# A change to a kernel

A Trainium2 kernel in raw Bass. Each change is traced through the code before it is run; then its result is given, and at the end why.

## The inputs

From the reference program:

~~~python
D_MODEL = 1024
BATCH = 1
SEQ = 256
DEPTH = 1
CHUNK = 64
D_SSM = D_MODEL // 2
SSM_GROUP = 16
N_GROUPS = D_SSM // SSM_GROUP
STATE = 64
N_HEADS = 8
HEAD_DIM = 64
D_ATTN = N_HEADS * HEAD_DIM
D_IN = D_SSM + 3 * D_ATTN
D_FF = 4 * D_MODEL
Q_BLOCK = 128
EPS = 1e-6
DT_MIN = 1e-3
DT_MAX = 1e-1
DEPTH_2 = 2
MLA_HEADS = 8
MLA_NOPE = 64
MLA_ROPE = 32
MLA_V = 64
MLA_Q_RANK = 256
MLA_KV_RANK = 128
NSA_HEADS = 8
NSA_KV_HEADS = 2
NSA_HPG = NSA_HEADS // NSA_KV_HEADS
NSA_HD = 64
NSA_ROT = NSA_HD // 4
L_CMP = 32
S_CMP = 16
CMP_HIDDEN = 128
L_SLC = 64
N_SEL = 16
WINDOW = 512
ROPE_THETA = 500000.0
D_FF_2 = 2816
ALPHA = (2 * DEPTH_2) ** 0.25
BETA = (8 * DEPTH_2) ** -0.25
LN_EPS = 1e-5
RMS_EPS = 1e-6
NEG = -1e30
BIG = 1e30
SPLITS = (MLA_Q_RANK, MLA_KV_RANK, MLA_ROPE, NSA_HEADS * NSA_HD, 6 * NSA_KV_HEADS * NSA_HD, 3 * NSA_HEADS, D_MODEL, D_MODEL)
D_IN_2 = sum(SPLITS)
_drawn_inputs = setup_inputs
def setup_inputs(seed=0):
    out = dict(first_inputs(seed))
    for name, value in second_inputs(seed + 1).items():
        if name != "x":
            out[name + "_2"] = value
    return out
def setup_inputs(seed=0):
    import zlib
    import numpy as np
    out = dict(_drawn_inputs(seed))
    spreads = {}
    factors = {'norm_mix': 5.144,
     'A_re': 64.0,
     'A_im': 3.159,
     'log_dt': 3.368,
     'B_re': 4.492,
     'B_im': 4.495,
     'C_re': 4.512,
     'C_im': 4.514,
     'b_glu': 8.0,
     'b_gate': 8.0,
     'norm_mlp': 3.25,
     'norm_final': 2.691,
     'q_norm_g_2': 8.0,
     'kv_norm_g_2': 8.0,
     'cmp_pe_k_2': 8.0,
     'cmp_k_w1_2': 3.432,
     'cmp_k_b1_2': 37.444,
     'cmp_k_w2_2': 3.366,
     'cmp_pe_v_2': 6.732,
     'cmp_v_b1_2': 8.0}
    for name, (base, spread) in spreads.items():
        noise = np.random.default_rng([zlib.crc32(name.encode()), seed]).standard_normal(out[name].shape)
        drawn = base * np.exp(spread * noise) if base else spread * noise
        out[name] = __import__('jax').numpy.asarray(drawn.astype(out[name].dtype))
    for name, factor in factors.items():
        out[name] = (out[name] * factor).astype(out[name].dtype)
    return out
~~~

## The kernel

This version passes the check below. Parts that the changes do not touch are left out, as marked.

~~~python
from contextlib import ExitStack
import numpy as np
import concourse.bass as bass
from concourse import mybir
F32 = mybir.dt.float32
F32R = mybir.dt.float32r
BF16 = mybir.dt.bfloat16
ALU = mybir.AluOpType
ACT = mybir.ActivationFunctionType
AX = mybir.AxisListType
P = 128
T = 256
NTT = T // P
D = 1024
KD = D // P
DS = 512
KS = DS // P
HEADS = 8
HD = 64
# ... lines 20 to 24 left out
LAYERS = 2
SLAB = 2048
# ... lines 27 to 33 left out
Q_RANK, KV_RANK, ROPE_M = 256, 128, 32
QK_M = HD + ROPE_M
SCALE_M = QK_M ** -0.5
# ... lines 37 to 39 left out
S_CMP, L_CMP = 16, 32
N_CMP = (T - L_CMP) // S_CMP + 1
KVH = 2
HPG = HEADS // KVH
C_Q, C_KV = 0, Q_RANK
C_QN = C_KV + KV_RANK + ROPE_M
# ... lines 46 to 51 stand in the diff
                     ("b_gate", 16), ("A_re", 16), ("A_im", 16)):
    ROW1[_name] = _n
# ... lines 54 to 66 left out
def shape_tables():
    def rope(rot, rows, at):
# ... lines 69 to 74 left out
        for a in at:
# ... lines 76 to 78 left out
            s[a + half:a + rot] = sin.T
            for r in range(half):
                perm[a + half + r, a + r] = 1.0
                perm[a + r, a + half + r] = 1.0
# ... lines 83 to 88 stand in the diff
    slabs, used, last = [], [0, 0, 0], [1, 2]
    def oldest():
        return 3 - sum(last)
    def add(what, part, slot=None):
        if slot is None:
            slot = oldest()
        slabs.append((what, part, slot, used[slot]))
        used[slot] += 1
        if slot != last[1]:
            last[:] = [last[1], slot]
    where = {}
    def mark(name):
        where[name] = len(slabs)
# ... lines 102 to 136 left out
    for l in range(LAYERS):
        mark(("fa", l))
        ffn("fa", l)
        mark(("in2", l))
        for n in (6, 0, 1, 2, 3, 4, 5):
# ... lines 142 to 150 stand in the diff
        for n in range(8):
            add("gate2", (l, n))
        mark(("proj", l))
        for n, w in enumerate(("proj_m", "proj_n", "proj_m", "proj_n")):
# ... lines 155 to 161 left out
def hybrid_ssm_attention_kernel(nc, a, out):
    slabs, where = plan()
    for n, (_, _, slot, _u) in enumerate(slabs):
# ... lines 165 to 168 left out
    for what, part, slot, _u in slabs:
        total[slot] += num_loads(what, part)
        loads_so_far.append(total[slot])
    with ExitStack() as ctx:
        def sb(name, shape, dt=F32):
            return ctx.enter_context(nc.sbuf_tensor(name, shape, dt))
        def sem(name):
            return ctx.enter_context(nc.semaphore(name))
        banks = ctx.enter_context(nc.psum_tensor("bank", [P, 8, 512], F32))
        bank = [banks[:, i, :] for i in range(8)]
        raw = sb("raw", [P, 3, SLAB])
        wh = sb("wh", [P, 3, SLAB], F32R)
        wl = sb("wl", [P, 3, SLAB], F32R)
# ... lines 182 to 186 left out
        bh = sb("bh", [P, KD, T], F32R)
        bl = sb("bl", [P, KD, T], F32R)
        hh = sb("hh", [P, 2, T], F32R)
        hl = sb("hl", [P, 2, T], F32R)
        ckh = sb("ckh", [P, T], F32R)
        ckl = sb("ckl", [P, T], F32R)
        act_out = sb("act_out", [P, 2, T])
        hid = sb("hid", [P, 2, T])
# ... lines 195 to 197 left out
        late_prod = sb("late_prod", [P, 2, 4, T])
        shared = sb("shared", [P, 4096])
        small = sb("small", [P, 4096])
# ... lines 201 to 204 left out
        cmp_w2 = sb("cmp_w2", [P, LAYERS, 2, 2, HD])
        ident = sb("ident", [P, P])
        identb = sb("identb", [P, P], BF16)
        causal = sb("causal", [P, P], BF16)
        earlier = sb("earlier", [P, P], BF16)
        suffix = sb("suffix", [P, P])
# ... lines 211 to 216 stand in the diff
        kcc = sb("kcc", [P, KVH * N_CMP])
        half_b = sb("half_b", [P, 2 * KD])
# ... lines 219 to 225 left out
        split = [sem(f"split{i}") for i in range(3)]
        used = [sem(f"used{i}") for i in range(3)]
# ... lines 228 to 233 stand in the diff
        tr_ready = sem("tr_ready")
        norm_in = sem("norm_in")
# ... lines 236 to 263 left out
        def two(b):
            return b[:, :].rearrange("p (a t) -> p a t", a=2)
        def chain(eng, count, s, ins):
            count[0] += 1
            ins.then_inc(s, 1)
            eng.wait_ge(s, count[0])
        def slab_view(buf, slot, kt, c):
            return buf[:, slot, 0:kt * c].rearrange("p (k c) -> p k c", c=c)
        def cols(w, c0, c):
            return w[:, bass.ds(c0, c)].rearrange("(k p) c -> p k c", p=P)
        def rows(w, k0, kt):
            return w[bass.ds(k0 * P, kt * P), :].rearrange("(k p) c -> p k c", p=P)
        def slab_loads(what, part, slot):
            def one(w_cols, kt, c):
                return [(slab_view(raw, slot, kt, c), w_cols)]
# ... lines 279 to 299 left out
            if what == "in2":
# ... lines 301 to 313 left out
                v = slab_view(raw, slot, KD, WCOLS)
                return [(v[:, :, j * P:(j + 1) * P], cols(w, C_KVN + (2 + i - 5 + 2 * j) * P, P)) for j in range(2)]
            if what == "uq":
# ... lines 317 to 324 stand in the diff
                return one(cols(a["w_proj_mla_2"][l], i * 512, 512), KS, 512)
            if what == "proj_n":
                v, half = slab_view(raw, slot, KS, 512), HPG * HD
                return [(v[g * HD:(g + 1) * HD], a["w_proj_nsa_2"][l][g * half:(g + 1) * half, bass.ds(i * 512, 512)]
                         .rearrange("(k p) c -> p k c", p=HD)) for g in range(KVH)]
# ... lines 330 to 338 stand in the diff
            if not (isinstance(more, int) and u + more == 0):
                sp.wait_ge(split[slot], more + u)
            for dst, src in slab_loads(what, part, slot):
                sp.dma_start(dst, src).then_inc(raw_full[slot], 16)
        def slab_pieces(buf, n, halves):
            what, part, slot, _u = slabs[n]
            if what == "in2" and part[1] in (2, 3):
                v = slab_view(buf, slot, KD, WCOLS)
# ... lines 347 to 352 stand in the diff
            act.wait_ge(raw_full[slot], more * 16 + 16 * loads_so_far[n])
            if not (isinstance(more, int) and u + more == 0):
                act.wait_ge(used[slot], more + u)
            for src, dst in zip(slab_pieces(raw, n, False), slab_pieces(wh, n, True)):
                ins = act.copy(dst, src)
            ins.then_inc(rounded[slot], 1)
        def dve_split(dve, n, more=0):
            what, part, slot, u = slabs[n]
            dve.wait_ge(rounded[slot], more + u + 1)
            for src, upper, dst in zip(slab_pieces(raw, n, False), slab_pieces(wh, n, True), slab_pieces(wl, n, True)):
                ins = dve.tensor_tensor(dst, src, upper.bitcast(F32), ALU.subtract)
            ins.then_inc(split[slot], 1)
        def act_round_half(act, n, j):
            _w, _p, slot, u = slabs[n]
            if j == 0:
                act.wait_ge(raw_full[slot], 16 * loads_so_far[n])
                act.wait_ge(used[slot], u)
# ... lines 370 to 382 left out
        def pe_slab(pe, n, more=0):
            slot, u = slabs[n][2:]
            pe.wait_ge(split[slot], more + u + 1)
            return slot
        def mm3(pe, o, wa, wb, xa, xb, start, stop, swap=False):
            for n, (w, x) in enumerate(((wa, xa), (wa, xb), (wb, xa))):
                if swap:
                    w, x = x, w
                mm = pe.matmul(o, w, x, start=start and n == 0, stop=stop and n == 2, skip_group_check=True)
            return mm
# ... lines 393 to 845 left out
        def norm_act(act, idx, tb, kt, scale, y, o_h, meanwhile=None):
# ... lines 847 to 871 left out
        def v2(l, name):
            return lambda k: vec2[:, l, ROW2[name] + k:ROW2[name] + k + 1]
        gflat = gates[:, :, :].rearrange("p a t -> p (a t)")
        flat = lambda t: t[:, :, :].rearrange("p a t -> p (a t)")
# ... lines 876 to 897 left out
        mk = lambda *names: [sem(n) for n in names]
# ... lines 899 to 909 left out
        def wait_used(eng, n):
            slot, c = used_by(n)
            eng.wait_ge(used[slot], c)
# ... lines 913 to 1008 left out
        def pool_consts(pool):
            def link(ins):
                chain(pool, pool_n, pool_chain, ins)
            link(pool.memset(ident[:, :], 0.0))
            link(pool.affine_select(out=ident[:, :], in_=ident[:, :], compare_op=ALU.not_equal, fill=1.0, base=0,
                                    pattern=[[-1, P]], channel_multiplier=1))
# ... lines 1015 to 1017 left out
            pool.affine_select(out=suffix[:, :], in_=suffix[:, :], compare_op=ALU.is_ge, fill=0.0, base=0,
                               pattern=[[-1, P]], channel_multiplier=1).then_inc(consts, 1)
            pool.memset(minus1[:, :], -1.0).then_inc(consts, 1)
            link(pool.memset(causal[:, :], 0.0))
            pool.affine_select(out=causal[:, :], in_=causal[:, :], compare_op=ALU.is_ge, fill=NEG, base=0,
                               pattern=[[-1, P]], channel_multiplier=1).then_inc(consts, 1)
            link(pool.memset(earlier[:, :], 0.0))
            pool.affine_select(out=earlier[:, :], in_=earlier[:, :], compare_op=ALU.is_gt, fill=NEG, base=0,
                               pattern=[[1, P]], channel_multiplier=-1).then_inc(consts, 1)
            pool.memset(zero_w[:, :].bitcast(F32), 0.0).then_inc(consts, 1)
            for t, v, f in ((cmask, 0.0, NEG), (cvalid, 1.0, 0.0)):
                link(pool.memset(t[:, :, :], v))
                pool.affine_select(out=t[:, :, :], in_=t[:, :, :], compare_op=ALU.is_ge, fill=f, base=1 - L_CMP,
                                   pattern=[[P, NTT], [-S_CMP, N_CMP]], channel_multiplier=1).then_inc(consts, 1)
# ... lines 1032 to 1037 stand in the diff
                return pool.affine_select(out=v, in_=v, compare_op=ALU.is_gt, fill=0.0, base=0,
                                          pattern=[[0, 2], [1, P]], channel_multiplier=-1)
            for h in range(HEADS):
# ... lines 1041 to 1056 left out
        START_DVE, START_ACT = 2, (2, 2)
# ... lines 1058 to 1695 left out
        cos_n, sin_n, cos_m, sin_m = (tables[:, i * T:(i + 1) * T] for i in range(4))
        perm_n, perm_m = tables[:, 4 * T:4 * T + P], tables[:, 4 * T + P:4 * T + 2 * P]
# ... lines 1698 to 1703 left out
        qm, km = sq, tmp
        cq = small[:, 0:512].rearrange("p (k t) -> p k t", k=2)
        ckv, kpe = small[:, 512:768], small[0:ROPE_M, 768:1024]
        kper = small[0:ROPE_M, 1024:1280]
        gn_f = small[32:56, 768:1024]
        gn = small[:, 1280:1328].rearrange("p (a h c) -> p a h c", a=NTT, c=3)
        rope_raw = [small[:, 1344 + 512 * i:1856 + 512 * i].rearrange("p (a t) -> p a t", a=2) for i in range(2)]
# ... lines 1711 to 1733 stand in the diff
        NS = 2 * (8 - EARLY)
        C0 = 2
# ... lines 1736 to 1759 left out
        def b2_sp(sp, l):
            if l == 0:
                sp.wait_ge(y_done, ST)
# ... lines 1763 to 1768 stand in the diff
                sp_slab(sp, n)
            b2_ffn_sp(sp, l, "fb")
        def pe_perm(pe, l, r):
            n = NROPE * l + r
            pe.wait_ge(lin2[r % 2], 8 * l + RAW_AT[r])
            pe.wait_ge(bank7_free, B7 * l + r + 1)
            if n == 0:
                pe.wait_ge(rope_in, 16)
            w = T if r == 2 else 2 * T
            raw_ = rope_raw[r % 2]
            pe.matmul(bank[7][:, 0:w], perm_n, raw_[:, 0:w // T, :], start=True, stop=True).then_inc(perm_done, 1)
        def pe_scores(pe, l, p):
            if p >= 1:
                pe.wait_ge(exp_done, NU * l + 2 * p)
            pair = [unit(p, e) for e in range(2)]
            for tt in range(NTT):
                c = unit_cols(tt)
                for e, (q_, k_, _v, _h, _w) in enumerate(pair):
                    pe.matmul(bank[e][:, c], q_(slice(tt * P, (tt + 1) * P)), k_(slice(0, (tt + 1) * P)), start=tt == 0, stop=True,
                              skip_group_check=True)
# ... lines 1789 to 1792 left out
        def pe_turn(pe, l, p):
            for e in range(2):
# ... lines 1795 to 1800 left out
                mm.then_inc(t_done, 1)
        def pe_values(pe, l, p):
            pair = [unit(p, e) for e in range(2)]
# ... lines 1804 to 1806 left out
            if first and group > 0:
                pe.wait_ge(o2_taken, 8 * l + group)
            pe.wait_ge(t_taken, NU * l + 2 * p + 2)
# ... lines 1810 to 1813 left out
            for e in range(2):
                mm = pe.matmul(o[e][:, P:T], pair[e][2](1), pt[e][:, T:3 * P], start=False, stop=True, skip_group_check=True)
                if w != 2:
# ... lines 1817 to 1827 stand in the diff
            nj = BIG[("fa", l)]
            ffn_pe(pe, where[("fa", l)], SLABS2, True, SLABS1 + 2 * l * SLABS2, nj)
            n0 = where[("in2", l)]
            first_tokens(pe, n0, 5, nj)
            for i in range(6):
# ... lines 1833 to 1838 left out
                elif i >= 3:
                    pe.wait_ge(lin2[i % 2], 8 * l + (i - 1) // 2)
                slot = slabs[n][2]
                if i != 1:
# ... lines 1843 to 1854 stand in the diff
                    qi, qt = norms[("q", l)]
                    norm_pe(pe, qi, qt, 2)
# ... lines 1857 to 1867 left out
            n = where[("uq", l)]
            slot = pe_slab(pe, n)
            for k in range(2):
# ... lines 1871 to 1932 stand in the diff
                for hp in range(HPG):
                    mm = pe.matmul(o7[:, tt, hp], q_n[:, hp, tt * P:(tt + 1) * P], kcc[:, :].rearrange("p (g c) -> p g c", g=KVH),
                                   start=tt + hp == 0, stop=True, skip_group_check=True)
            mm.then_inc(cs_done, 1)
            pe.wait_ge(m_roped, l + 1)
            pe.wait_ge(km_k, 4 * l + 4)
            pe.wait_ge(km_pe, l + 1)
            for s in range(NP + 2):
                if s < NP:
                    pe_scores(pe, l, s)
                if s < NS:
                    i, j = EARLY + s // 2, 2 * (s % 2)
                    n = where[("gate2", l)] + i
                    if j == 0:
                        pe.wait_ge(lin2[i % 2], 8 * l + 4 + i // 2)
# ... lines 1948 to 1970 stand in the diff
            def free_banks():
                for b in range(2):
                    pe.wait_ge(lin2[b], 8 * (l + 1))
            pe_up(pe, where[("proj", l)], l + 1, lambda: pe.wait_ge(o2_taken, 8 * l + 8), lambda: pe.wait_ge(o2_taken, 8 * l + 4),
# ... lines 1975 to 1977 left out
        def act_exp(act, l, p, e):
            n, i = NU * l + 2 * p + e, 2 * (p % 2) + e
            act.wait_ge(max_done, n + 1)
            if p >= 2:
                act.wait_ge(t_done, n - 3)
# ... lines 1983 to 1986 left out
            mm.then_inc(exp_done, 1)
        def act_turned(act, l, p, e):
            n = NU * l + 2 * p + e
            act.wait_ge(t_done, n + 1)
            if p >= 2:
                act.wait_ge(o_done, n - 3)
            act.copy(probs_t[2 * (p % 2) + e], bank[2 + e][:, 0:ATT]).then_inc(t_taken, 1)
        def group_ends(p):
            return p < HEADS // 2 or (p - HEADS // 2) % 2 == 1
        def act_blocks(act, l, i):
# ... lines 1997 to 2003 stand in the diff
                        ins = act.copy(o[64 * par:64 * par + 64, 8 * half:8 * half + 8, g, :],
                                       src[64 * g:64 * g + 64, par, :, half:half + N_CMP])
            ins.then_inc(x_blocks, 1)
        def act_gates(act, l, i):
            wait_used(act, where[("gate2", l)] + i)
            act.activation(gates[:, 2 * i:2 * i + 2, :], two(bank[4 + i % 2]), ACT.Tanh, scale=0.5).then_inc(lin2[i % 2], 1)
        def b2_act(act, l):
# ... lines 2011 to 2017 left out
            act.copy(vsw, bank[5].rearrange("p (a w d) -> p a w d", a=NTT, w=2)).then_inc(v_read, 1)
            for i in range(6):
                n = n0 + 1 + i
                act_round(act, n + 2)
                if i == 5:
                    act.wait_ge(lin2[0], 8 * l + 3)
# ... lines 2024 to 2027 left out
                if 2 <= r < NROPE:
                    act.wait_ge(rope_done, NROPE * l + r - 1)
                elif r >= 0 and l > 0:
                    act.wait_ge(rope_done, NROPE * l)
                if i == 0:
                    act.copy(cq, two(b)).then_inc(norm_in, 2)
                    idx, tb = norms[("q", l)]
                    norm_squares(act, tb, 2, lambda k: cq[:, k, :])
# ... lines 2036 to 2042 stand in the diff
                elif i in (2, 3):
                    act.activation(rope_raw[r % 2], two(b), ACT.Copy, scale=SCALE_N).then_inc(lin2[i % 2], 1)
# ... lines 2045 to 2047 left out
                elif i == 4:
                    act.copy(rope_raw[r % 2][:, 0, :], b[:, 0:T])
                    act.copy(vc, b[:, T:2 * T]).then_inc(lin2[0], 2)
                else:
                    act.copy(rope_raw[r % 2], two(b)).then_inc(lin2[1], 1)
                    act_blocks(act, l, 0)
            n = where[("uq", l)]
            act_round(act, n + 2)
# ... lines 2056 to 2078 stand in the diff
            act.wait_ge(cs_shift, l + 1)
            act.activation(c_scores, c_scores, ACT.Exp).then_inc(cs_exp, 1)
            for s in range(NP + 2):
# ... lines 2082 to 2091 left out
                if s >= 2 and group_ends(s - 2):
                    act.wait_ge(o_done, NU * l + 2 * (s - 1))
                    act.copy(bh[:, out_group(s - 2), :], bank[6][:, 0:T]).then_inc(o2_half, 1)
# ... lines 2095 to 2106 left out
            else:
                act.activation(affine[:, 0, 1:2], quarter[:, 1:2], ACT.Sqrt)
                for tt in range(NTT):
                    act.wait_ge(tok_stats, 2 * J_LAST + tt + 1)
                    act.activation(affine[:, tt, 0:1], moments[:, tt, 1:2], ACT.Sqrt,
                                   bias=quarter[:, 3:4]).then_inc(tok_root, 1)
# ... lines 2113 to 2142 left out
        def b2_dve(dve, l):
            link = lambda ins: chain(dve, dve_n, dve_chain, ins)
            TT = lambda o, x, y, op: link(dve.tensor_tensor(o, x, y, op))
# ... lines 2146 to 2150 left out
            for i in range(7):
# ... lines 2152 to 2157 left out
                if i == 2:
                    dve.wait_ge(gn_t, l + 1)
                    dve.tensor_scalar(gn.rearrange("p a h c -> p (a h c)"), bank[7][:, 0:NTT * 3 * HEADS], 0.5, 0.5,
                                      ALU.mult, ALU.add).then_inc(bank7_free, 1)
# ... lines 2162 to 2165 left out
                    dve_rope(dve, l, i - 3)
                if i >= 5:
# ... lines 2168 to 2185 stand in the diff
            dve.tensor_tensor(qm[r, :, :], qm[r, :, :], m_sin[r, :, :], ALU.add).then_inc(m_roped, 1)
            dve_split(dve, where[("ukv", l)] + 2)
            dve.wait_ge(w2_done, 2 * l + 1)
            for g in range(KVH):
                r = slice(g * HD, (g + 1) * HD)
# ... lines 2191 to 2202 stand in the diff
            dve_split(dve, where[("gate2", l)] + 3)
            dve.wait_ge(cs_done, l + 1)
            s4 = lambda t_: t_.rearrange("p (a h c) -> p a h c", a=NTT, c=N_CMP)
# ... lines 2206 to 2208 left out
            dve.tensor_tensor(s4(c_scores), s4(bank[7][:, 0:240]), bc4(cmask), ALU.add).then_inc(bank7_free, 1)
            dve.wait_ge(bank7_free, B7 * (l + 1))
            link(dve.tensor_reduce(c_sums[:, 0, :], s3, AX.X, ALU.max))
            dve.tensor_tensor(s3, s3, bc3(c_sums[:, 0, :]), ALU.subtract).then_inc(cs_shift, 1)
            for e in range(2):
                dve_max(dve, l, 0, e)
            dve.wait_ge(cs_exp, l + 1)
# ... lines 2216 to 2220 left out
            dve.tensor_tensor(s4(c_scores), s4(c_scores), bc4(cvalid), ALU.mult).then_inc(cs_ready, 1)
            for s in range(NP + 2):
# ... lines 2223 to 2225 left out
                for e in range(2):
                    if 1 <= s < NS + 1:
# ... lines 2228 to 2237 stand in the diff
                                      ALU.subtract).then_inc(o2_taken, 1)
            for b in range(2):
                dve.wait_ge(lin2[b], 8 * (l + 1))
# ... lines 2241 to 2267 left out
        def sp_output(sp):
            o = out[0].rearrange("(a p) d -> p a d", p=P)
            for n, (tt, half) in enumerate(((0, 0), (0, 1), (1, 0), (1, 1))):
                c = slice(half * 512, (half + 1) * 512)
                sp.wait_ge(out_dve, n + 1)
                sp.dma_start(o[:, tt, c], res_tok[:, tt, c]).then_inc(out_done, 16)
            sp.wait_ge(out_done, 16 * 4)
# ... lines 2275 to 2281 left out
            sp_output(sp)
        @block.gpsimd
# ... lines 2284 to 2289 stand in the diff
            b1_act(act)
            for l in layers:
# ... lines 2292 to 2322 left out
~~~

## The check

Each version is built for the chip and then run in the instruction-level simulator with its race detector on. The run must end, and the outputs must be finite and agree with the reference within bounds. A version can fail by a data race, a semaphore race, a deadlock, NaN or inf, wrong values, a read of memory that it has not written, or a refusal by the build. The simulator fills memory that was never written with NaN and refuses most reads of bytes that still belong to an earlier tile. The race detector takes semaphore waits and drains, with what follows from them, as order. Queue order serves between TensorE's matmuls and transposes, except in the row-tile case below; on another engine it does not order a compute instruction's write after an earlier compute instruction's read, whatever the distance. It also counts as data races, when nothing orders them, two engines on one PSUM bank and 32-partition quadrant, reads included; two matmuls from different row tiles of one tiling mode into one bank and quadrant; and two Pool instructions in which different Q7 cores both read or both write the same 16 partitions, the cores being counted from each operand's start partition. A wait on an engine's compute instruction covers its earlier compute instructions. Most reads of SBUF or PSUM bytes last written under another tensor's name are refused, padding included.

## Change 1, to the kernel above

~~~diff
--- before.py
+++ after.py
@@ -46,6 +46,8 @@
 C_KVN = C_QN + HEADS * HD
 C_GN = C_KVN + 6 * KVH * HD
 C_GM = C_GN + 3 * HEADS
+C_KVG = KV_RANK + ROPE_M + 3 * HEADS
+C_KPR = KV_RANK + HD + ROPE_M
 ROW1 = {}
 _n = 0
 for _name, _rows in (("norm_mix", 8), ("norm_mlp", 8), ("norm_final", 8), ("D_skip", 4), ("b_glu", 4),
@@ -83,6 +85,7 @@
         return c, s, perm
     cn, sn, pn = rope(ROT_N, P, (0, HD))
     cm, sm, pm = rope(ROPE_M, P, (0, HD))
+    sm[QK_M:] = sm[HD:QK_M]
     steps = np.broadcast_to(np.arange(T, dtype=np.float32), (P, T))
     return np.concatenate([cn, sn, cm, sm, pn, pm, steps], axis=1)
 def plan():
@@ -142,9 +145,6 @@
             add("in2", (l, n))
         mark(("uq", l))
         add("uq", (l, 0))
-        mark(("cmp", l))
-        add("cmp_k", (l, 0))
-        add("cmp_v", (l, 0))
         mark(("ukv", l))
         add("ukv", (l, 0))
         mark(("gate2", l))
@@ -211,6 +211,8 @@
         minus1 = sb("minus1", [P, P])
         mean_w = sb("mean_w", [P, P])
         zero_w = sb("zero_w", [P, P], F32R)
+        sum4 = sb("sum4", [P, KVH * N_CMP])
+        own_head = sb("own_head", [P, HPG, KVH])
         cmask = sb("cmask", [P, NTT, N_CMP])
         cvalid = sb("cvalid", [P, NTT, N_CMP])
         cols1 = sb("cols1", [P, 16, 16])
@@ -228,6 +230,8 @@
         dve_chain, act_chain, pool_chain = sem("dve_chain"), sem("act_chain"), sem("pool_chain")
         dve_n, act_n, pool_n = [0], [0], [0]
         consts = sem("consts")
+        cmp_consts = sem("cmp_consts")
+        cmp_in = [sem("cmp_in0"), sem("cmp_in1")]
         vec_in = sem("vec_in")
         x_in = [sem("x_in0"), sem("x_in1")]
         ssm_in = sem("ssm_in")
@@ -317,8 +321,6 @@
                 return one(cols(a["w_uq_2"][l], 0, HEADS * QK_M), 2, HEADS * QK_M)
             if what == "ukv":
                 return one(cols(a["w_ukv_2"][l], 0, 2 * HEADS * HD), 1, 2 * HEADS * HD)
-            if what in ("cmp_k", "cmp_v"):
-                return one(cols(a[what + "_w1_2"][l], 0, P), 16, P)
             if what == "gate2":
                 return one(cols(a["w_in_2"][l], C_GM + i * WCOLS, WCOLS), KD, WCOLS)
             if what == "proj_m":
@@ -330,9 +332,7 @@
             assert what == "out2"
             return one(rows(a["w_out_2"][l], i * 2, 2), 2, D)
         def slab_words(what, part):
-            if what == "in2" and part[1] == 1:
-                return KD * (KV_RANK + ROPE_M + 3 * HEADS)
-            return {"uq": 2 * HEADS * QK_M, "ukv": 2 * HEADS * HD}.get(what, SLAB)
+            return SLAB
         def sp_slab(sp, n, part=None, more=0):
             what, p0, slot, u = slabs[n]
             part = p0 if part is None else part
@@ -347,6 +347,21 @@
                 if halves:
                     return [v.rearrange("p k (h g d) -> p g k h d", g=KVH, d=HD)[:, g] for g in range(KVH)]
                 return [v.rearrange("p k (g h d) -> p g k h d", g=KVH, d=HD)[:, g] for g in range(KVH)]
+            if what == "in2" and part[1] == 1:
+                v = slab_view(buf, slot, KD, C_KPR if halves else C_KVG)
+                if halves:
+                    return [v[:, :, 0:C_KVG], v[:, :, C_KPR - ROPE_M:C_KPR - ROPE_M // 2], v[:, :, C_KPR - ROPE_M // 2:]]
+                return [v, v[:, :, KV_RANK + ROPE_M // 2:KV_RANK + ROPE_M], v[:, :, KV_RANK:KV_RANK + ROPE_M // 2]]
+            if what == "uq":
+                v = slab_view(buf, slot, 2 * HEADS, P if halves else QK_M)
+                if halves:
+                    return [v[:, :, 0:QK_M], v[:, :, QK_M:QK_M + ROPE_M // 2], v[:, :, QK_M + ROPE_M // 2:]]
+                return [v, v[:, :, HD + ROPE_M // 2:QK_M], v[:, :, HD:HD + ROPE_M // 2]]
+            if what == "ukv":
+                v = buf[:, slot, 0:2 * HEADS * HD]
+                if halves:
+                    return [v.rearrange("p (a h d) -> p a h d", a=2, d=HD)]
+                return [v.rearrange("p (h a d) -> p a h d", a=2, d=HD)]
             return [buf[:, slot, 0:slab_words(what, part)]]
         def act_round(act, n, more=0):
             what, part, slot, u = slabs[n]
@@ -1032,6 +1047,18 @@
         def pool_zeros(pool):
             for t in b_diag + c_t + [kcc[:, :]]:
                 pool.memset(t, 0.0).then_inc(zeroed, 1)
+        def pool_cmp_consts(pool):
+            def link(ins):
+                chain(pool, pool_n, pool_chain, ins)
+            link(pool.memset(sum4[:, :], 0.0))
+            for j in range(4):
+                link(pool.affine_select(out=sum4[:, :], in_=sum4[:, :], compare_op=ALU.not_equal, fill=1.0, base=-32 * j,
+                                        pattern=[[-1, KVH * N_CMP]], channel_multiplier=1))
+            link(pool.memset(own_head[:, :, :], 1.0))
+            link(pool.affine_select(out=own_head[:, :, :], in_=own_head[:, :, :], compare_op=ALU.is_ge, fill=0.0, base=0,
+                                    pattern=[[-N_CMP, HPG], [-HPG * N_CMP, KVH]], channel_multiplier=1))
+            pool.affine_select(out=own_head[:, :, :], in_=own_head[:, :, :], compare_op=ALU.is_ge, fill=0.0, base=N_CMP - 1,
+                               pattern=[[N_CMP, HPG], [HPG * N_CMP, KVH]], channel_multiplier=-1).then_inc(cmp_consts, 1)
         def b1_pool(pool):
             def keep_earlier_keys(t):
                 v = t.rearrange("p (a b) -> p a b", b=P)[:, 0:3:2, :]
@@ -1711,23 +1738,26 @@
         rope_tmp = small[:, 2368:2880].rearrange("p (a t) -> p a t", a=2)
         c_scores = small[:, 0:240]
         c_sums = small[:, 240:288].rearrange("p (c n) -> p c n", c=3)
-        vcc = small[0:N_CMP, 320:448]
-        chid = [small[:, 448 + 32 * i:448 + 32 * i + 2 * N_CMP] for i in range(2)]
+        chid = [small[:, 448:448 + KVH * N_CMP], small[:, 0:HEADS * N_CMP]]
         m_sin = small[:, 1344:3392].rearrange("p (a t) -> p a t", a=HEADS)
-        ctok = [small[0:2 * N_CMP, 512 + P * i:512 + P * (i + 1)] for i in range(2)]
+        ctok = [small[:, 512 + P * i:512 + P * (i + 1)] for i in range(2)]
         late = late_prod[:, :, :, :].rearrange("p i a t -> p (i a t)")
         probs = [flat(hid)[:, 0:ATT], flat(act_out)[:, 0:ATT], late[:, 0:ATT], late[:, ATT:2 * ATT]]
         probs_t = [flat(stat)[:, 0:ATT], small[:, 768:768 + ATT], late[:, 2 * ATT:3 * ATT], late[:, 3 * ATT:4 * ATT]]
-        p_cmp_t = small[0:N_CMP, 1344:3392]
-        x_f = [flat(act_out)[:, 0:480], flat(hid)[:, 0:480]]
-        x_halves = [[flat(t_)[:, 512 * i:512 * i + 480] for t_ in (bh, bl)] for i in range(2)]
-        (rope_in, perm_done, rope_done, m_read, m_perm, m_sined, m_roped, km_k, km_pe, kpe_perm, x_blocks, x_l, chid_in, w2_done, ctok_in, ctok_t, w2_read, cs_done, cs_shift, cs_exp, cs_ready, ct_done, ct_taken, a_done, max_done, exp_done, p_ready, t_done, t_taken, o_done, o2_half, o2_taken, bank7_free, tok_done, out_dve, out_done) = mk(
-            "rope_in", "perm_done", "rope_done", "m_read", "m_perm", "m_sined", "m_roped", "km_k", "km_pe", "kpe_perm", "x_blocks", "x_l", "chid_in", "w2_done", "ctok_in", "ctok_t", "w2_read", "cs_done", "cs_shift", "cs_exp", "cs_ready", "ct_done", "ct_taken", "a_done", "max_done", "exp_done", "p_ready", "t_done", "t_taken", "o_done", "o2_half", "o2_taken", "bank7_free", "tok_done", "out_dve", "out_done")
+        p_cmp_t = small[0:HEADS * N_CMP, 1344:1344 + T]
+        v_blocks = small[0:HEADS * N_CMP, 1600:2112].rearrange("p (h c) -> p h c", h=HPG)
+        x_f = [flat(t_).rearrange("p (s c) -> p s c", s=16) for t_ in (act_out, hid)]
+        cmp_w1 = [t_.rearrange("p (s c) -> p s c", s=16) for t_ in (late_prod[:, :, :, :].rearrange("p i a t -> p (i a t)"),
+                                                                    gflat[:, 2048:4096])]
+        kpe_rot = small[HD:QK_M, 768:1024]
+        (rope_in, perm_done, rope_done, m_read, m_sined, m_roped, km_k, km_pe, x_blocks, x_sum, chid_in, w2_done, ctok_in, ctok_t, w2_read, cs_done, cs_shift, cs_exp, cs_ready, ct_done, ct_taken, a_done, max_done, exp_done, p_ready, t_done, t_taken, o_done, o2_half, o2_taken, bank7_free, tok_done, out_dve, out_done) = mk(
+            "rope_in", "perm_done", "rope_done", "m_read", "m_sined", "m_roped", "km_k", "km_pe", "x_blocks", "x_sum", "chid_in", "w2_done", "ctok_in", "ctok_t", "w2_read", "cs_done", "cs_shift", "cs_exp", "cs_ready", "ct_done", "ct_taken", "a_done", "max_done", "exp_done", "p_ready", "t_done", "t_taken", "o_done", "o2_half", "o2_taken", "bank7_free", "tok_done", "out_dve", "out_done")
         lin2 = [sem("in_read0"), sem("in_read1")]
         v_read = sem("v_read")
+        cmp_done = sem("cmp_done")
         NROPE = 4
         RAW_AT = (1, 2, 2, 3)
-        B7 = NROPE + 3
+        B7 = NROPE + 2
         NU = HEADS + 2 * HEADS
         EARLY = 2
         NP = NU // 2
@@ -1763,6 +1793,9 @@
                 sp.dma_start(tables[:, 0:4 * T + 2 * P], a["shape_tables"][:, 0:4 * T + 2 * P]).then_inc(rope_in, 16)
             b2_ffn_sp(sp, l, "fa")
             for n in range(where[("in2", l)], where[("fb", l)]):
+                if n == where[("in2", l)] + 4:
+                    for i, nm in enumerate(("cmp_k_w1_2", "cmp_v_w1_2")):
+                        sp.dma_start(cmp_w1[i], cols(a[nm][l], 0, P)).then_inc(cmp_in[i], 16)
                 if n == where[("out2", l)]:
                     sp.wait_ge(a_done, NU * l + HEADS)
                     gain_loads(sp, BIG[("mix", l)])
@@ -1817,11 +1850,9 @@
                     mm.then_inc(o_done, 1)
             if w == 2:
                 if p == HEADS // 2 + 1:
-                    pe.wait_ge(ct_taken, 4 * l + 4)
-                for e in range(2):
-                    h = pair[e][3]
-                    pe.matmul(o[e][:, 0:T], vcc[:, e * HD:(e + 1) * HD], p_cmp_t[:, h * T:(h + 1) * T], start=False, stop=True,
-                              skip_group_check=True).then_inc(o_done, 1)
+                    pe.wait_ge(ct_taken, l + 1)
+                pe.matmul(bank[6][:, 0:T], v_blocks[:, pair[0][3], :], p_cmp_t, start=False, stop=True,
+                          skip_group_check=True).then_inc(o_done, 2)
         def out_group(p):
             return p if p < HEADS // 2 else HEADS // 2 + (p - HEADS // 2) // 2
         def b2_pe(pe, l):
@@ -1843,12 +1874,12 @@
                     lin_pe(pe, n, b)
                 else:
                     pe_slab(pe, n)
-                    c = KV_RANK + ROPE_M + 3 * HEADS
+                    c = C_KPR
                     for k in range(KD):
                         mm3(pe, bank[b][:, 0:T], slab_view(wh, slot, KD, c)[:, k, 0:P], slab_view(wl, slot, KD, c)[:, k, 0:P],
                             uh[:, k, :], ul[:, k, :], k == 0, k == KD - 1)
                     for k in range(KD):
-                        mm = mm3(pe, bank[b][0:56, T:2 * T], slab_view(wh, slot, KD, c)[:, k, P:c],
+                        mm = mm3(pe, bank[b][0:QK_M, T:2 * T], slab_view(wh, slot, KD, c)[:, k, P:c],
                                  slab_view(wl, slot, KD, c)[:, k, P:c], uh[:, k, :], ul[:, k, :], k == 0, k == KD - 1)
                     mm.then_inc(used[slot], 1)
                 if i == 1:
@@ -1871,62 +1902,54 @@
                 pe.wait_ge(small_out, qt + k + 1)
             for h in range(HEADS):
                 for k in range(2):
-                    mm = mm3(pe, bank[h // 2][0:QK_M, (h % 2) * T:(h % 2 + 1) * T],
-                             slab_view(wh, slot, 2, HEADS * QK_M)[:, k, h * QK_M:(h + 1) * QK_M],
-                             slab_view(wl, slot, 2, HEADS * QK_M)[:, k, h * QK_M:(h + 1) * QK_M],
+                    mm = mm3(pe, bank[h // 2][:, (h % 2) * T:(h % 2 + 1) * T],
+                             slab_view(wh, slot, 2, HEADS * P)[:, k, h * P:(h + 1) * P],
+                             slab_view(wl, slot, 2, HEADS * P)[:, k, h * P:(h + 1) * P],
                              hh[:, k, :], hl[:, k, :], k == 0, k == 1)
             mm.then_inc(used[slot], 1)
             pe_perm(pe, l, 3)
             pe.wait_ge(small_out, vt + 1)
             def cmp_hidden(i):
-                n = where[("cmp", l)] + i
-                slot = pe_slab(pe, n)
-                pe.wait_ge(x_l, 2 * l + i + 1)
-                xh, xl = (t_.rearrange("p (s c) -> p s c", s=16) for t_ in x_halves[i])
+                pe.wait_ge(cmp_in[i], 16 * (l + 1))
+                pe.wait_ge(x_sum, 2 * l + i + 1)
                 for k in range(16):
-                    mm = mm3(pe, bank[6 + i][0:2 * N_CMP, 0:P], slab_view(wh, slot, 16, P)[:, k, :], slab_view(wl, slot, 16, P)[:, k, :],
-                             xh[:, k, :], xl[:, k, :], k == 0, k == 15, swap=True)
-                mm.then_inc(used[slot], 1)
+                    r = slice(32 * (k % 4), 32 * (k % 4) + 32)
+                    mm = pe.matmul(bank[6 + i][r, 0:P], x_f[i][:, k, :], cmp_w1[i][:, k, :], start=k < 4, stop=k >= 12,
+                                   skip_group_check=True)
+                mm.then_inc(cmp_done, 1)
             def cmp_turn(i):
                 pe.wait_ge(ctok_in, 2 * l + i + 1)
-                pe.transpose(bank[6 + i][:, T:T + 2 * N_CMP], ctok[i], ident[0:2 * N_CMP, 0:2 * N_CMP]).then_inc(ctok_t, 1)
+                pe.matmul(bank[6 + i][:, T:T + KVH * N_CMP], ctok[i], sum4[:, :], start=True, stop=True).then_inc(ctok_t, 1)
+            if l == 0:
+                pe.wait_ge(cmp_consts, 1)
             cmp_hidden(0)
-            for b in range(4):
-                pe.wait_ge(m_read, 4 * l + b + 1)
-                pe.matmul(bank[b][HD:QK_M, :], perm_m[HD:QK_M, HD:QK_M], qm[HD:QK_M, 2 * b:2 * b + 2, :], start=True,
-                          stop=True).then_inc(m_perm, 1)
             pe.wait_ge(bank7_free, B7 * l + NROPE + 1)
             cmp_hidden(1)
             cmp_turn(0)
             n = where[("ukv", l)]
             slot = pe_slab(pe, n)
-            wk = lambda w_: slab_view(w_, slot, 1, 2 * HEADS * HD)[:, 0, :].rearrange("p (h c) -> p h c", h=HEADS)
+            wk, wv = ([w_[:, slot, i * DS:(i + 1) * DS] for w_ in (wh, wl)] for i in range(2))
             for tt in range(NTT):
                 pe.wait_ge(lin2[tt], 8 * l + 3)
                 c = slice(tt * P, (tt + 1) * P)
-                mm = mm3(pe, bank[4 + tt][:, :], ckh[:, c], ckl[:, c], wk(wh)[:, :, HD:], wk(wl)[:, :, HD:], True, True)
+                mm = mm3(pe, bank[4 + tt][:, :], ckh[:, c], ckl[:, c], *wv, True, True)
             mm.then_inc(tok_done, 1)
             cmp_turn(1)
-            for h in range(HEADS):
-                if h % 2 == 0:
-                    pe.wait_ge(m_sined, 4 * l + h // 2 + 1)
-                mm = mm3(pe, bank[h // 2][0:HD, (h % 2) * T:(h % 2 + 1) * T], wk(wh)[:, h, 0:HD], wk(wl)[:, h, 0:HD], ckh[:, :], ckl[:, :],
+            pe.wait_ge(m_read, 4 * l + 2)
+            for j in range(HEADS // 2):
+                c = slice(j * P, (j + 1) * P)
+                mm = mm3(pe, bank[j // 2][:, (j % 2) * T:(j % 2 + 1) * T], wk[0][:, c], wk[1][:, c], ckh[:, :], ckl[:, :],
                          True, True)
             mm.then_inc(used[slot], 1)
             pe.wait_ge(lin2[0], 8 * l + 4)
             lin_pe(pe, where[("gate2", l)], 4)
             pe.wait_ge(chid_in, 2 * l + 2)
-            pe.matmul(bank[7][0:ROPE_M, 0:T], perm_m[0:ROPE_M, 0:ROPE_M], kpe, start=True, stop=True).then_inc(kpe_perm, 1)
             pe.matmul(bank[6][:, 0:2 * N_CMP], cmp_w2[:, l, 0, :, :].rearrange("p a d -> p (a d)"), chid[0],
                       start=True, stop=True).then_inc(w2_done, 1)
-            for g in range(KVH):
-                mm = pe.matmul(bank[7][0:N_CMP, T + g * HD:T + (g + 1) * HD], chid[1][:, g * N_CMP:(g + 1) * N_CMP], cmp_w2[:, l, 1, 0, :],
-                               start=True, stop=True)
-            mm.then_inc(w2_done, 1)
+            pe.matmul(bank[7][0:HEADS * N_CMP, T:T + HD], chid[1], cmp_w2[:, l, 1, 0, :], start=True, stop=True).then_inc(w2_done, 1)
             pe.wait_ge(lin2[1], 8 * l + 4)
             lin_pe(pe, where[("gate2", l)] + 1, 5)
             pe.wait_ge(w2_read, 2 * l + 2)
-            pe.wait_ge(bank7_free, B7 * l + NROPE + 2)
             pe.wait_ge(rope_done, NROPE * l + NROPE)
             o7 = bank[7][:, 0:NTT * HEADS * N_CMP].rearrange("p (a g h c) -> p a h g c", a=NTT, g=KVH, h=HPG)
             for tt in range(NTT):
@@ -1948,23 +1971,18 @@
                         pe_slab(pe, n)
                     lin_quarter(pe, n, 4 + i % 2, j)
                 if s == NP:
-                    pe.wait_ge(ct_taken, 4 * l + 4)
+                    pe.wait_ge(ct_taken, l + 1)
                     zero_bank(pe, 7)
                 if 1 <= s <= NP:
                     pe_turn(pe, l, s - 1)
                 if s < NS:
                     lin_quarter(pe, n, 4 + i % 2, j + 1)
-                if C0 <= s < C0 + 4:
-                    q = s - C0
-                    if q == 0:
-                        pe.wait_ge(cs_ready, l + 1)
-                        pe.wait_ge(bank7_free, B7 * l + B7)
-                    else:
-                        pe.wait_ge(ct_taken, 4 * l + q)
-                    for h in (2 * q, 2 * q + 1):
-                        for tt in range(NTT):
-                            mm = pe.transpose(bank[7][0:N_CMP, (h % 2) * T + tt * P:(h % 2) * T + (tt + 1) * P],
-                                              c_scores[:, (tt * HEADS + h) * N_CMP:(tt * HEADS + h + 1) * N_CMP], ident[:, :])
+                if s == C0:
+                    pe.wait_ge(cs_ready, l + 1)
+                    pe.wait_ge(bank7_free, B7 * l + B7)
+                    for tt in range(NTT):
+                        mm = pe.transpose(bank[7][0:HEADS * N_CMP, tt * P:(tt + 1) * P],
+                                          c_scores[:, tt * HEADS * N_CMP:(tt + 1) * HEADS * N_CMP], ident[:, :])
                     mm.then_inc(ct_done, 1)
                 if s >= 2:
                     pe_values(pe, l, s - 2)
@@ -1997,7 +2015,7 @@
             if i == 0:
                 act.wait_ge(rope_done, NROPE * l + 3)
             src = (kc, vc)[i].rearrange("p (c s q) -> p q s c", s=8, q=2)
-            o = x_f[i].rearrange("p (s g c) -> p s g c", s=16, g=KVH)
+            o = x_f[i][:, :, 0:KVH * N_CMP].rearrange("p s (g c) -> p s g c", g=KVH)
             for par in range(2):
                 for g in range(KVH):
                     for half in range(2):
@@ -2036,7 +2054,8 @@
                 elif i == 1:
                     act.copy(ckv, b[:, 0:T]).then_inc(norm_in, 1)
                     act.activation(gn_f, b[32:56, T:2 * T], ACT.Tanh, scale=0.5).then_inc(gn_in, 1)
-                    act.copy(kpe, b[0:ROPE_M, T:2 * T]).then_inc(lin2[1], 1)
+                    act.copy(kpe, b[0:ROPE_M, T:2 * T])
+                    act.copy(kpe_rot, b[HD:QK_M, T:2 * T]).then_inc(lin2[1], 1)
                     idx, tb = norms[("q", l)]
                     norm_act(act, idx, tb, 2, float(D // Q_RANK), lambda k: cq[:, k, :], lambda k: hh[:, k, :],
                              meanwhile=lambda: norm_squares(act, norms[("kv", l)][1], 1, lambda k: ckv))
@@ -2056,23 +2075,25 @@
             wait_used(act, n)
             act.wait_ge(tok_out, out_count(nj, 1, 1))
             for b in range(4):
-                act.activation(qm[0:QK_M, 2 * b:2 * b + 2, :], two(bank[b])[0:QK_M], ACT.Copy, scale=SCALE_M).then_inc(m_read, 1)
+                act.activation(qm[:, 2 * b:2 * b + 2, :], two(bank[b]), ACT.Copy, scale=SCALE_M).then_inc(m_read, 1)
             for i in range(2):
-                n = where[("cmp", l)] + i
-                act_round(act, n + 2)
-                wait_used(act, n)
-                act.copy(ctok[i], bank[6 + i][0:2 * N_CMP, 0:P]).then_inc(ctok_in, 1)
+                act.wait_ge(cmp_done, 2 * l + i + 1)
+                act.copy(ctok[i], bank[6 + i][:, 0:P]).then_inc(ctok_in, 1)
             act_round(act, where[("ukv", l)] + 2)
             act.wait_ge(tok_done, l + 1)
             for tt in range(NTT):
                 act.copy(vm[:, tt, :], bank[4 + tt][:, :]).then_inc(lin2[tt], 1)
             for i in range(2):
                 act.wait_ge(ctok_t, 2 * l + i + 1)
-                act.activation(chid[i], bank[6 + i][:, T:T + 2 * N_CMP], ACT.Gelu_apprx_tanh,
-                               bias=v2(l, ("cmp_k_b1", "cmp_v_b1")[i])(0)).then_inc(chid_in, 1)
+                o, z = chid[i], bank[6 + i][:, T:T + KVH * N_CMP]
+                if i == 1:
+                    o = o.rearrange("p (g h c) -> p g h c", g=KVH, c=N_CMP)
+                    z = z.rearrange("p (g h c) -> p g h c", g=KVH, h=1).to_broadcast([P, KVH, HPG, N_CMP])
+                act.activation(o, z, ACT.Gelu_apprx_tanh, bias=v2(l, ("cmp_k_b1", "cmp_v_b1")[i])(0)).then_inc(chid_in, 1)
             wait_used(act, where[("ukv", l)])
-            for b in range(4):
-                act.copy(km[0:HD, 2 * b:2 * b + 2, :], two(bank[b])[0:HD]).then_inc(km_k, 1)
+            for b in range(2):
+                for e in range(2):
+                    act.copy(km[0:HD, 4 * b + e:4 * b + e + 3:2, :], two(bank[b])[e * HD:(e + 1) * HD]).then_inc(km_k, 1)
             for i in range(EARLY):
                 act_round(act, where[("gate2", l)] + i + 2)
                 act_gates(act, l, i)
@@ -2168,18 +2189,16 @@
                     c = i - 5
                     dve.wait_ge(x_blocks, 2 * l + 2)
                     pe_rows = vec2[:, l, ROW2[("cmp_pe_k", "cmp_pe_v")[c]]:ROW2[("cmp_pe_k", "cmp_pe_v")[c]] + 16]
-                    x3 = x_f[c].rearrange("p (s c) -> p s c", s=16)
-                    TT(x3, x3, pe_rows.rearrange("p (s o) -> p s o", o=1).to_broadcast([P, 16, 2 * N_CMP]), ALU.add)
-                    link(dve.tensor_copy(x_halves[c][0], x_f[c]))
-                    dve.tensor_tensor(x_halves[c][1], x_f[c], x_halves[c][0].bitcast(F32), ALU.subtract).then_inc(x_l, 1)
-            dve_split(dve, where[("cmp", l)] + 1)
-            dve_split(dve, where[("cmp", l)] + 2)
-            bc = lambda t_, r: t_[r].rearrange("p (a t) -> p a t", a=1).to_broadcast([ROPE_M, 2, T])
-            r = slice(HD, QK_M)
+                    x3 = x_f[c][:, :, 0:KVH * N_CMP]
+                    dve.memset(x_f[c][:, :, KVH * N_CMP:], 0.0)
+                    dve.tensor_tensor(x3, x3, pe_rows.rearrange("p (s o) -> p s o", o=1).to_broadcast([P, 16, 2 * N_CMP]),
+                                      ALU.add).then_inc(x_sum, 1)
+            dve_split(dve, where[("uq", l)] + 2)
+            r, rot = slice(HD, QK_M), slice(QK_M, P)
             for b in range(4):
-                dve.wait_ge(m_perm, 4 * l + b + 1)
-                dve.tensor_tensor(m_sin[r, 2 * b:2 * b + 2, :], two(bank[b])[r], bc(sin_m, r), ALU.mult).then_inc(m_sined, 1)
-            dve_split(dve, where[("cmp", l)] + 3)
+                dve.wait_ge(m_read, 4 * l + b + 1)
+                dve.tensor_tensor(m_sin[r, 2 * b:2 * b + 2, :], qm[rot, 2 * b:2 * b + 2, :],
+                                  sin_m[rot].rearrange("p (a t) -> p a t", a=1).to_broadcast([ROPE_M, 2, T]), ALU.mult).then_inc(m_sined, 1)
             all_heads = lambda t_: t_[r].rearrange("p (a t) -> p a t", a=1).to_broadcast([ROPE_M, HEADS, T])
             TT(qm[r, :, :], qm[r, :, :], all_heads(cos_m), ALU.mult)
             dve.wait_ge(m_sined, 4 * l + 4)
@@ -2191,12 +2210,18 @@
                 ins = dve.tensor_copy(kcc[r, g * N_CMP:(g + 1) * N_CMP], bank[6][r, g * N_CMP:(g + 1) * N_CMP])
             ins.then_inc(w2_read, 1)
             dve.wait_ge(w2_done, 2 * l + 2)
-            dve.tensor_copy(vcc, bank[7][0:N_CMP, T:T + P]).then_inc(w2_read, 1)
+            dve.wait_ge(m_roped, l + 1)
+            if l == 0:
+                dve.wait_ge(cmp_consts, 1)
+            dve.tensor_tensor(v_blocks.rearrange("p h (g d) -> p (h g) d", g=KVH),
+                              bank[7][0:HEADS * N_CMP, T:T + HD].rearrange("p (a d) -> p a d", a=1)
+                              .to_broadcast([HEADS * N_CMP, HEADS, HD]),
+                              own_head[0:HEADS * N_CMP].rearrange("p h (g o) -> p (h g) o", o=1)
+                              .to_broadcast([HEADS * N_CMP, HEADS, HD]), ALU.mult).then_inc(w2_read, 1)
             r = slice(0, ROPE_M)
-            dve.wait_ge(kpe_perm, l + 1)
-            dve.tensor_tensor(rope_tmp[r, 0, :], bank[7][r, 0:T], sin_m[r], ALU.mult).then_inc(bank7_free, 1)
+            dve.wait_ge(lin2[1], 8 * l + 1)
+            TT(rope_tmp[r, 0, :], kpe_rot, sin_m[HD:QK_M], ALU.mult)
             TT(kper, kpe, cos_m[r], ALU.mult)
-            dve.wait_ge(bank7_free, B7 * l + NROPE + 2)
             TT(kper, kper, rope_tmp[r, 0, :], ALU.add)
             dve.tensor_copy(km[HD:QK_M, :, :], kper.rearrange("p (a t) -> p a t", a=1).to_broadcast([ROPE_M, HEADS, T])).then_inc(km_pe, 1)
             dve_split(dve, where[("gate2", l)] + 2)
@@ -2228,10 +2253,9 @@
                         dve_split_quarter(dve, where[("gate2", l)] + EARLY + (s - 1) // 2 + 2, 2 * ((s - 1) % 2) + e)
                     if s < NP:
                         dve_weigh(dve, l, s, e)
-                if C0 <= s < C0 + 4:
-                    q = s - C0
-                    dve.wait_ge(ct_done, 4 * l + q + 1)
-                    dve.tensor_copy(p_cmp_t[:, 2 * T * q:2 * T * (q + 1)], bank[7][0:N_CMP, :]).then_inc(ct_taken, 1)
+                if s == C0:
+                    dve.wait_ge(ct_done, l + 1)
+                    dve.tensor_copy(p_cmp_t, bank[7][0:HEADS * N_CMP, 0:T]).then_inc(ct_taken, 1)
                 if s >= 2 and group_ends(s - 2):
                     dve.wait_ge(o2_half, 8 * l + out_group(s - 2) + 1)
                     dve.tensor_tensor(bl[:, out_group(s - 2), :], bank[6][:, 0:T], bh[:, out_group(s - 2), :].bitcast(F32),
@@ -2284,6 +2308,7 @@
         def _(pool):
             pool_consts(pool)
             pool_zeros(pool)
+            pool_cmp_consts(pool)
             b1_pool(pool)
         @block.scalar
         def _(act):
~~~

### Trace

1. Hunks in order.
- Constants C_KVG = 128+32+24 = 184 and C_KPR = 128+64+32 = 224.
- `sm[QK_M:] = sm[HD:QK_M]` fills sine rows 96:128.
- `plan` loses two cmp slabs per layer.
- New `sum4` [128,30], `own_head` [128,4,2], `cmp_consts`, `cmp_in`.
- `slab_loads` drops cmp; `slab_words` is always 2048; `slab_pieces` gains in2 part 1, uq and ukv layouts.
- Pool builds the two constants.
- `small` views move (chid, ctok, p_cmp_t, v_blocks, kpe_rot); x_f is 16x32; cmp_w1 lies in late_prod and the gates tail; m_perm and kpe_perm go; B7 = NROPE+2.
- SP loads cmp_w1.
- PE: compressed values, kv/uq/ukv layouts, column-tiled cmp_hidden, one transpose round at s == C0.
- ACT: kpe_rot, full qm, ctok, chid broadcast, km.
- DVE: pad memset, m_sin, v_blocks, kper, p_cmp_t.

2. in2 part 1. Raw is [8,184]; `wh` is [8,224]. Columns 0:184 are copied, 192:208 come from raw 144:160, and 208:224 from raw 128:144. PE reads `[:, k, P:c]`, 96 columns, so output rows 0:32 are kpe, 32:56 the gate logits and 64:96 the rotated kpe. Columns 184:192 are not written by this slab: can they be NaN? They sit at words k*224+184 up to 1759 of a slot whose earlier slabs, under the same names `wh` and `wl`, fill up to 2048 words. They are stale and finite, are ordered by the earlier split, and feed only rows 56:64, which no copy reads (`b[0:ROPE_M]`, `b[32:56]`, `b[HD:QK_M]`). The exact widths of earlier slabs are left out.

3. uq. Raw 2*768 is viewed as [16,96], the result as [16,128]. Target 96:112 takes raw 80:96 and 112:128 takes 64:80. The old permutation set `perm[a + half + r, a + r]`, so output a+r was input a+half+r: the same swap. M = 128 into `bank[h // 2]`, 256 columns at h%2, stays in one bank. ACT copies 128 rows with one scale, so the rotated half is scaled too.

4. m_sin. DVE waits `m_read, 4 * l + b + 1`, then multiplies `qm[rot]` by `sin_m[rot]`, both SBUF inputs at partition 96, hence one quadrant; the Trainium skill on the Vector engine asks exactly that. Row 96+r of sine equals row 64+r. m_sin overlaps rope_raw and rope_tmp columns: could PE's perm 3 still be reading rope_raw[1]? The removed m_perm wait used to follow it. `dve_rope(dve, l, i - 3)` runs to r = 3 at i = 6, before these writes, and it consumes the perm result; its `perm_done` wait is in lines left out. The bank-7 count agrees: cmp_hidden(1) waits NROPE+1 = 5 frees.

5. Banks 0 to 3 afterwards. K products go to `bank[j // 2]`, banks 0 and 1, after `m_read, 4 * l + 2`, which is ACT's copy of those two. Banks 2 and 3 are next written by pe_turn, after `m_roped`, which follows `m_read` 4. DVE no longer reads the uq products in these banks.

6. ukv. Pieces reorder (h a d) into (a h d), three free dims, like the existing in2 piece. wk is words 0:512, wv 512:1024. j = 0 gives heads 0,1; j = 1 heads 2,3 in bank 0. ACT b=0,e=0 writes heads 0:3:2 = 0,2 from rows 0:64; b=1,e=1 writes 5:8:2 = 5,7 from rows 64:128. Four km_k increments meet `4 * l + 4`.

7. Slab pipeline. ACT's loop ends at n0+8 = uq+1 = ukv. Then uq+2 = gate2_0, ukv+2 = gate2_1, then gate2_2 and gate2_3. DVE's printed splits are uq+2, ukv+2, gate2+2, gate2+3: the same list. gate2_0's slot was last used by an in2 slab that PE finishes before uq; gate2_1 needs uq used, already waited; gate2_2 needs ukv used, waited. No cycle appears.

8. cmp_w1. SP issues at in2+4, after sp_slab(in2+3) waited for an in2 split. Each view is 16*128 = 2048 words. In layer 1 the earlier probabilities in late_prod and gates of layer 0 are consumed before that layer's feed-forward ends. Use of late_prod and gates in the first block or the feed-forward is left out; this is the least visible order. PE waits `cmp_in[i], 16 * (l + 1)`, one semaphore per load. Gate columns 2048 on are written only at i >= 4, after cmp_hidden(1).

9. cmp_hidden. Each stationary is [128,32], outputs at partitions 0, 32, 64, 96: column tiles with full rows, a form the Trainium skill allows in one bank at disjoint quadrants. k = 0..3 start, one per quadrant, so a start clears only its own quadrant; k = 4, 8, 12 accumulate to quadrant 0. Pads 30:32 are zeroed by `dve.memset(x_f[c][:, :, KVH * N_CMP:], 0.0)` before the add whose increment is x_sum; DVE completion covers the memset. All 128 rows of ctok are thus written and finite.

10. cmp_turn. `sum4` is 1 where p - c = 32j, so ctok.T @ sum4 adds four quadrants into 30 columns. PE waits cmp_consts; the select links put sum4 before it. ctok lies on ckv, whose readers finish before `small_out, vt + 1`, waited before cmp_hidden; ACT then waits cmp_done.

11. chid[1] is small 0:120, over cq. PE's small_out waits precede cmp_hidden, and ACT waits ctok_t. c_scores later overwrite it, after cs_done, which follows the w2 matmuls. The broadcast order (g h c) gives 120 columns, so `bank[7][0:120, T:T+64]` holds value rows (g,h,c).

12. v_blocks. own_head is 1 where 0 <= p-15h-60g <= 14. The product reads one PSUM tensor and one SBUF tensor, legal. Its columns 1600:2112 overlie m_sin rows 64:96; `dve.wait_ge(m_roped, l + 1)` closes that write after read. c_scores per tt are 120 columns (g h c), transposed to rows of the same order, so `v_blocks[:, pair[0][3], :]` selects head h for both groups, provided pair 0 is group 0; the old `vcc[:, e * HD:...]` shows it. `o_done` gains 2 as before.

13. Bank 7 counts. Gate 1, perms 4, scores 1: six = B7. The kpe use and its wait went together. o7 waits `w2_read, 2 * l + 2`; transposes wait B7; zero_bank waits `ct_taken, l + 1`, one increment per layer.

14. kper. kpe_rot and `sin_m[HD:QK_M]` both start at 64. `lin2[1], 8 * l + 1` is ACT's first increment of the layer and covers kpe. probs_t[1] overwrites 768 on only after scores, which need km_pe.

15. Weighing. No printed line gives a fault. Riskiest is the DMA into late_prod and gates, ordered by SP's preceding slab wait on split; next the m_sin overwrite, closed by dve_rope(3). The forecast is a pass, with doubt on the left-out users of those buffers.

Verdict before the run: it passes the check (chance of passing: 81 in 100).

### Result

The version passed the check. It also gave the right result on a Trainium2 chip.

## Why change 1 passed

A near version failed with a data race:

~~~text
RaceCondition: Single-core race (core 0)
WRITE(small) without proper synchronization with prior op READ(small) which is DVE instruction #543, but this WRITE is only synchronized with DVE instructions through #542.
Prior Instruction I-3181 : DVE TensorTensor wait:S[m_sined]>=4 out=[dt.float32@sq_set+131072:[[2048, 32], [1, 2048]]] in=[dt.float32@sq_set+131072:[[2048, 32], [1, 2048]], dt.float32@small_set+263488:[[4096, 32], [1, 2048]]] op=AluOpType.add  update:S[m_roped]++1
[cut]
~~~

From that version to this one:

~~~diff
--- before.py
+++ after.py
@@ -2211,4 +2211,5 @@
             ins.then_inc(w2_read, 1)
             dve.wait_ge(w2_done, 2 * l + 2)
+            dve.wait_ge(m_roped, l + 1)
             if l == 0:
                 dve.wait_ge(cmp_consts, 1)
~~~

The easiest place to break was `v_blocks`, `small[0:HEADS * N_CMP, 1600:2112]`. It lies over `m_sin`, `small[:, 1344:3392]`, which DVE's own add into `qm` reads on rows 64:96. The `w2_done` wait in front of the `v_blocks` multiply leads back through PE and ACT, and nothing printed on that path waits for that add. The line that keeps the write after the read is `dve.wait_ge(m_roped, l + 1)`, since the add increments `m_roped`.

That line is the whole difference from the near version. Its message names the prior read: DVE TensorTensor with `wait:S[m_sined]>=4`, `update:S[m_roped]++1`, input `small_set+263488`, which is 64 * 4096 + 1344, the start of `m_sin[r]`. The write is synchronized only through DVE #542, and the read is #543. The writer is cut off; it is likely the `v_blocks` multiply, the write that directly follows the added wait.

The deciding rule is the check's: on an engine other than TensorE, queue order does not order a compute instruction's write after an earlier compute instruction's read, whatever the distance. The near version on a chip: not run.

The trace in hindsight. The forecast was right. Step 12 decided it: it found `v_blocks` columns 1600:2112 over `m_sin` rows 64:96 and closed the write after read with `dve.wait_ge(m_roped, l + 1)`, the exact line that the near version lacks. Step 15 ranks the load of `cmp_w1` as riskiest, though the near run broke at step 12's place. Steps 2, 4, 8, 10 and 12 rest partly on left-out lines: earlier slab widths, the `perm_done` wait inside `dve_rope`, other users of `late_prod` and the gates, readers of `ckv`, and the group of pair 0. The pass settles those doubts for the simulator; the chip run gave the right result as well.

To carry over. When a change lets a compute instruction write a new view over a buffer that an earlier compute instruction of the same non-TensorE engine read, look for a semaphore wait or an explicit drain that covers that read itself; under this check, neither queue order nor a wait on another engine's unrelated work orders it.
